# A change to a kernel

A Trainium2 kernel in raw Bass. Each change is traced through the code before it is run; then its result is given, and at the end why.

## The inputs

From the reference program:

~~~python
D_MODEL = 1024
BATCH = 1
SEQ = 512
DEPTH = 2
SSD_D_INNER = D_MODEL
SSD_HEADDIM = 64
SSD_HEADS = SSD_D_INNER // SSD_HEADDIM
SSD_GROUPS = 2
SSD_STATE = 128
SSD_CONV = 5
SSD_CHUNK = 128
MLSTM_D = D_MODEL
MLSTM_HEADS = 8
MLSTM_HEADDIM = MLSTM_D // MLSTM_HEADS
MLSTM_CHUNK = 128
GLA_HEADS = 4
GLA_DK = D_MODEL // 2
GLA_DV = D_MODEL
GLA_HEAD_DK = GLA_DK // GLA_HEADS
GLA_HEAD_DV = GLA_DV // GLA_HEADS
GLA_RANK = 16
GLA_TAU = 16.0
GLA_CHUNK = 64
FFN_DIM = 11 * D_MODEL // 4
FFN_CONV = 3
NORM_EPS = 1e-6
SSD_XBC = SSD_D_INNER + 2 * SSD_GROUPS * SSD_STATE
L0_SPLITS = (SSD_D_INNER, SSD_XBC, 2 * SSD_HEADS, MLSTM_D, MLSTM_D, MLSTM_D, MLSTM_D, 4 * MLSTM_HEADS)
L0_IN = sum(L0_SPLITS)
L0_MIX = SSD_D_INNER + MLSTM_D
L1_SPLITS = (GLA_DK, GLA_DK, GLA_DV, GLA_DV, 2 * GLA_RANK)
L1_IN = sum(L1_SPLITS)
N_EVEN_LAYERS = (DEPTH + 1) // 2
N_ODD_LAYERS = DEPTH // 2
DEPTH_2 = 1
N_HEADS_A = 8
N_KV_HEADS_A = 2
HEAD_DIM_A = 64
IDX_HEADS = 8
IDX_DIM = 64
def setup_inputs(seed=0):
    out = dict(first_inputs(seed))
    for name, value in second_inputs(seed + 1).items():
        if name != "x":
            out[name + "_2"] = value
    return out
def setup_inputs(seed=0):
    import zlib
    import numpy as np
    out = dict(_drawn_inputs(seed))
    spreads = {}
    factors = {'ab_ig_bias': 4.478,
     'g_mix_2': 3.355,
     'b_gate_2': 8.0,
     'g_qa_2': 7.997,
     'g_ka_2': 8.0,
     'g_idx_k_2': 6.44,
     'conv_b_2': 21.535,
     'ln_g_2': 13.498,
     'ln_b_2': 35.763,
     'g_mem_2': 8.0,
     'g_qm_2': 8.0,
     'g_km_2': 8.0,
     'b_rg_2': 64.0,
     'b_re_2': 54.226,
     'g_ffn_2': 5.93}
    for name, (base, spread) in spreads.items():
        noise = np.random.default_rng([zlib.crc32(name.encode()), seed]).standard_normal(out[name].shape)
        drawn = base * np.exp(spread * noise) if base else spread * noise
        out[name] = jnp.asarray(drawn.astype(out[name].dtype))
    for name, factor in factors.items():
        out[name] = (out[name] * factor).astype(out[name].dtype)
    return out
~~~

## The kernel

This version passes the check below. Parts that the changes do not touch are left out, as marked.

~~~python
from contextlib import ExitStack
import numpy as np
import concourse.bass as bass
from concourse import mybir
F32 = mybir.dt.float32
F32R = mybir.dt.float32r
U32 = mybir.dt.uint32
I32 = mybir.dt.int32
ALU = mybir.AluOpType
ACT = mybir.ActivationFunctionType
AX = mybir.AxisListType
P = 128
T = 512
NT = T // P
D = 1024
KD = D // P
BANK = 512
# ... lines 18 to 33 left out
GLA_H, GLA_DK, GLA_DV, GLA_RANK, GLA_TAU, GLA_L = 4, 128, 256, 16, 16.0, 64
# ... lines 35 to 44 left out
NE, EPG, NG, EF = 32, 8, 4, 256
# ... lines 46 to 57 left out
        self.sem, self.base = sem, 0
# ... lines 59 to 72 left out
    k.nc, k.A = nc, A
    seen = {}
    def sb(name, shape, dt=F32, to=ctx):
        seen[name] = seen.get(name, 0) + 1
        name = name if seen[name] == 1 else f"{name}_{seen[name]}"
        return to.enter_context(nc.sbuf_tensor(name, shape, dt))
    def signal(name):
        return Signal(ctx.enter_context(nc.semaphore(name)))
    k.new_count = signal
    k.ps = ctx.enter_context(nc.psum_tensor("ps", [P, NBANKS, BANK], F32))
# ... lines 83 to 85 left out
    k.ident = sb("ident", [P, P])
# ... lines 87 to 95 left out
    k.up_loaded = [signal("up_loaded0"), signal("up_loaded1")]
# ... lines 97 to 108 left out
    k.x_ready = signal("x_ready")
    k.w_hi_ready, k.w_lo_ready, k.h_hi_ready, k.h_lo_ready, k.products = (
        signal(name) for name in ("w_hi_ready", "w_lo_ready", "h_hi_ready", "h_lo_ready", "products"))
# ... lines 112 to 120 left out
    k.sb = signal("step_sb")
# ... lines 122 to 124 left out
def load_weights(k, sp, w, width=None):
    s = sum(k.asked) % 2
    tiles, cols = w.shape[0] // P, w.shape[1]
# ... lines 128 to 137 left out
    nc, A = k.nc, k.A
    rows = k.h[:, :, :].rearrange("p a b -> p (a b)")[:, 0:7 * P].rearrange("p (g c) -> p g c", g=7)
# ... lines 140 to 187 left out
        def _(dve):
            norm_rows(k, dve, k.x, xn, NT, rows_loaded)
        @block.scalar
        def _(act):
            for g, r, ap in plan:
                nc.scalar.dma_start(rows[r:r + ap.shape[0], g, :], ap).then_inc(k.param_loaded.sem, 16)
            norm_root(k, act, NT)
# ... lines 195 to 211 left out
        def _(pe):
            for g in range(7):
                nc.tensor.transpose(k.ps[:, g, 0:used[g]], rows[0:used[g], g, :],
                                    k.ident[0:used[g], 0:used[g]]).then_inc(k.acc_ready.sem, 1)
        @block.scalar
        def _(act):
            for g in range(7):
                act.wait_ge(*k.acc_ready(g + 1))
                nc.scalar.copy(k.pcol[:, g, 0:used[g]], k.ps[:, g, 0:used[g]])
    k.acc_ready.close(7)
def fill_wait(k, bank, passes):
    for _ in range(passes):
        k.nc.tensor.matmul(k.ps[:, bank, :], k.ident[:, :], k.brow[:, 0:BANK], start=True, stop=True)
def norm_rows(k, dve, src, xn, tiles, loaded=None):
# ... lines 226 to 242 left out
def norm_to_cm(k, src, gain, dst, xn, tiles=NT, rows_done=False, loaded=None):
# ... lines 244 to 256 left out
        def _(act):
            if not rows_done:
                norm_root(k, act, tiles)
            for c in range(0, KD, 2):
                act.wait_ge(*k.acc_ready(c + 1))
                nc.scalar.activation(dst[:, c, 0:width], k.ps[:, c, 0:width], ACT.Copy, scale=gain[:, c:c + 1])
# ... lines 263 to 278 left out
def rest(engine, lo, whole, hi):
    return engine.tensor_tensor(lo, whole, hi.bitcast(F32), ALU.subtract)
def product(nc, out, left, right, start, stop, **more):
    nc.tensor.matmul(out, left[0], right[0], start=start, stop=False, **more)
    nc.tensor.matmul(out, left[0], right[1], start=False, stop=False, **more)
    return nc.tensor.matmul(out, left[1], right[0], start=False, stop=stop, **more)
# ... lines 285 to 295 left out
    for j, (w, layout, _) in enumerate(jobs):
        first, cols = len(accs), w.shape[1]
# ... lines 298 to 335 left out
        j, rows, cols = pieces[p]
# ... lines 337 to 342 left out
        block = own.enter_context(nc.Block(no_gpsimd_drain=True))
# ... lines 344 to 426 left out
        def _(dve):
            for c in range(KD if pieces and fresh else 0):
                dve.wait_ge(*k.h_hi_ready(c + 1))
                rest(nc.vector, h_lo[:, c, :], src[:, c, 0:width], h_hi[:, c, :]).then_inc(k.h_lo_ready.sem, 1)
            if vector is not None:
                vector(dve)
        @block.gpsimd
        def _(pool):
            for p, (j, rows, cols) in enumerate(pieces):
                pool.wait_ge(*k.w_hi_ready(p + 1))
                rest(nc.gpsimd, part(w_lo, p), chunk(j)[:, rows, cols], part(w_hi, p)).then_inc(k.w_lo_ready.sem, 1)
            pool.drain()
# ... lines 439 to 449 left out
def project_out(k, lhs, tiles, w, gain, next_gain, after=(), scratch=None, x_back=None):
# ... lines 451 to 455 left out
    for _ in chunks:
# ... lines 457 to 478 left out
        block = own.enter_context(nc.Block(no_gpsimd_drain=True))
# ... lines 480 to 539 left out
            def result(t):
                if gain is not None:
                    act.wait_ge(*k.products(bulk + t + 1))
                    root_of(t, whole(t), ss, root, k.root_ready)
# ... lines 544 to 584 left out
    for signal in (k.w_hi_ready, k.w_lo_ready, k.h_hi_ready, k.h_lo_ready):
        signal.close(tiles)
    k.products.close(bulk + NT)
    for signal in (k.x_ready, k.mean_ready, k.turned_read):
        signal.close(NT)
    for signal in (k.norm_ready, k.acc_ready):
# ... lines 591 to 689 left out
        self.after, self.done = [], []
# ... lines 691 to 702 left out
        for p, (j, _, c1, _, n) in enumerate(self.pieces):
# ... lines 704 to 711 left out
        for _ in jobs:
# ... lines 713 to 716 left out
        j, c0, c1, cols, _ = self.pieces[p]
# ... lines 718 to 720 left out
        _, c0, c1, cols, _ = self.pieces[p]
# ... lines 722 to 731 left out
    def rest(self, dve, p):
        k = self.k
        dve.wait_ge(*k.w_hi_ready(p + 1))
        rest(k.nc.vector, self.part(1, p), self.raw(p), self.part(0, p)).then_inc(k.w_lo_ready.sem, 1)
    def group(self, pe, p, bank_free, between=None):
        k = self.k
        j, c0, c1, _, n = self.pieces[p]
# ... lines 739 to 763 left out
        def _(pe):
            for c in range(KD):
                for t in range(NT):
                    last = nc.tensor.transpose(k.ps[:, c, t * P:(t + 1) * P], xn[:, t, c * P:(c + 1) * P], k.ident[:, :])
                last.then_inc(k.acc_ready.sem, 1)
        @block.scalar
        def _(act):
            for c in range(KD):
                act.wait_ge(*k.acc_ready(c + 1))
                nc.scalar.activation(h_hi[:, c, :], k.ps[:, c, :], ACT.Copy, scale=gain[:, c:c + 1]).then_inc(k.h_hi_ready.sem, 1)
        @block.vector
        def _(dve):
            for c in range(KD):
                dve.wait_ge(*k.h_hi_ready(c + 1))
                nc.vector.scalar_tensor_tensor(out=h_lo[:, c, :], in0=k.ps[:, c, :], scalar=gain[:, c:c + 1], in1=h_hi[:, c, :].bitcast(F32),
                                               op0=ALU.mult, op1=ALU.subtract)
# ... lines 780 to 1411 left out
        def _(sp):
            for t in range(NT):
                sp.dma_start(o[:, t, :], o_dram[t * P:(t + 1) * P, :]).then_inc(k.param_loaded.sem, 16)
# ... lines 1415 to 1434 left out
        def _(pool):
            for n, (d, c) in enumerate(steps[2:], 2):
                pool.wait_ge(*k.vc(n - 1))
                nc.gpsimd.tensor_tensor(state_of(cst, d, c + 1 - 2 * d), state_of(cst, d, c), per_head(r.sold[:, d, c, :]), ALU.mult).then_inc(k.ga.sem, 1)
            pool.drain()
# ... lines 1440 to 1497 left out
def mlstm_mix(k, g, r, q_cm, k_cm, v, cst, hm, o, sq, ms, b, first_out):
# ... lines 1499 to 1501 left out
    NUM, S, SI, ARG = 0, 3, (4, 7), 5
# ... lines 1503 to 1509 left out
    with nc.Block(no_gpsimd_drain=True) as block:
        @block.sync
        def _(sp):
            load_weights(k, sp, first_out)
        @block.tensor
        def _(pe):
# ... lines 1516 to 1521 left out
            def rows(n):
# ... lines 1523 to 1636 left out
        def _(sp):
            for w in after:
                if callable(w):
                    w(sp)
                else:
                    load_weights(k, sp, w)
# ... lines 1643 to 1654 left out
        def _(act):
            nc.scalar.activation(root, ms, ACT.Sqrt, bias=k.eps[:, 0:1], scale=1.0 / W).then_inc(k.root_ready.sem, 1)
            for c in range(0, KD, 2):
                act.wait_ge(*k.acc_ready(c + 1))
                nc.scalar.activation(dst[:, c, :], k.ps[:, c, :], ACT.Copy, scale=gain[:, c:c + 1])
# ... lines 1660 to 1678 left out
    nc, A, sb = k.nc, k.A, k.alloc
# ... lines 1680 to 1779 left out
def load_up(k, sp, w, s, at):
    wt = w.rearrange("(t p) n -> p t n", p=P)
    for half in range(2):
        sp.dma_start(up_slot(k, s)[:, :, half, :], wt[:, :, bass.ds(at + half * FFN, P)]).then_inc(k.up_loaded[s].sem, 16)
# ... lines 1784 to 1790 left out
def ffn(k, layer, gain, next_gain, after):
# ... lines 1792 to 1801 left out
    for _ in chunks:
# ... lines 1803 to 1813 left out
        sem, base = signal(0)
# ... lines 1815 to 1820 left out
    def down_parts(n):
        at = [0, 4 * D, 7 * D, 10 * D, 13 * D][n % ROWS_HELD]
        rows, left = area[:, at:at + 2 * D], area[:, at + 2 * D:at + 3 * D]
# ... lines 1824 to 1835 left out
    with ExitStack() as own:
# ... lines 1837 to 1841 left out
        block = own.enter_context(nc.Block(no_gpsimd_drain=True))
# ... lines 1843 to 1860 left out
        def _(pe):
# ... lines 1862 to 1872 left out
            def tile(n, t):
                rows, left = down_parts(n)
# ... lines 1875 to 1878 left out
            def turned(t):
# ... lines 1880 to 1918 left out
        def _(act):
            def split(i, s):
                wait(act, k.up_loaded[s], i, 32, 32)
                for half in range(2):
                    nc.scalar.copy(up_part(0, s, half), up_slot(k, s)[:, :, half, :]).then_inc(k.w_hi_ready.sem, 1)
# ... lines 1924 to 1935 left out
            def split_down(n):
# ... lines 1937 to 1940 left out
                rows, left = down_parts(n)
# ... lines 1942 to 1947 left out
            def result(t):
                act.wait_ge(*k.products(FT + bulk + t + 1))
                root_of(t, whole(t), ss, root, k.root_ready)
# ... lines 1951 to 1969 left out
        def _(dve):
# ... lines 1971 to 1974 left out
            def down_remainders(n):
                rows, left = down_parts(n)
# ... lines 1977 to 1998 left out
            def place(i, s):
                return slice(2 * i + s, 2 * i + s + 1) if isinstance(i, int) else bass.ds(2 * i + s, 1)
            def result(t):
# ... lines 2002 to 2034 left out
    for signal in (k.sa, k.sb, k.va):
# ... lines 2036 to 2043 left out
    for signal in (k.root_ready, k.x_ready, k.mean_ready, k.turned_read):
        signal.close(NT)
    for signal in (k.norm_ready, k.acc_ready):
# ... lines 2047 to 2062 left out
def gla_stream(k, jobs, b):
    nc = k.nc
    H, W = GLA_H, GLA_DV
    S = 1.0 / GLA_TAU
# ... lines 2067 to 2097 left out
    with nc.Block(no_gpsimd_drain=True) as block:
# ... lines 2099 to 2134 left out
        def _(pe):
# ... lines 2136 to 2145 left out
            def decay(i):
# ... lines 2147 to 2152 left out
                rows = slice(32 * d, 32 * d + GLA_RANK)
# ... lines 2154 to 2164 left out
            def scores(h):
# ... lines 2166 to 2170 left out
                for d in range(2):
                    for t in range(NT):
                        last = nc.tensor.matmul(k.ps[:, 4 + d, tok(t)], b.kd[:, tile(d, h), tok(t)], b.q_in[:, tile(d, h), tok(t)], start=True, stop=True,
                                                skip_group_check=True)
                    last.then_inc(scored.sem, 1)
            def states(g):
# ... lines 2177 to 2180 left out
                for h, d, c, _ in moves(g):
                    rows = slice((c % 2) * GLA_L, (c % 2 + 1) * GLA_L)
# ... lines 2183 to 2247 left out
        def _(act):
            def evacuate(a):
# ... lines 2250 to 2253 left out
                if j < 2:
                    nc.scalar.copy(b.v[:, t, j * BANK:(j + 1) * BANK], st.bank(a)).then_inc(k.acc_free.sem, 1)
                else:
                    nc.scalar.activation(b.r[:, a - 16, :], st.bank(a), ACT.Silu).then_inc(k.acc_free.sem, 1)
# ... lines 2258 to 2267 left out
            nc.scalar.copy(b.glr_w[0], k.glr_raw[:, :, :]).then_inc(glr_hi.sem, 1)
            for c in range(KD):
                nc.scalar.copy(b.h_hi[:, c, :], k.h[:, c, :]).then_inc(k.h_hi_ready.sem, 1)
                if c in (2, 5):
                    st.cast(act, c // 3, 1)
            for p in range(NP + 1):
                if p + LA < NP:
                    st.cast(act, p + LA, 1)
                if p == 0:
                    act.wait_ge(*k.products(1))
                    nc.scalar.copy(b.glr[:, :], k.ps[0:GLR_W, 7, :]).then_inc(glr_ready.sem, 1)
# ... lines 2279 to 2307 left out
                if p in TURNS:
                    u = TURNS[p]
                    d, h = order[u]
                    act.wait_ge(*turned(u + 1))
                    nc.scalar.copy(b.kw[:, u, :], k.ps[:, 4 + u % 2, :]).then_inc(kwt_ready.sem, 1)
# ... lines 2313 to 2320 left out
        def _(dve):
# ... lines 2322 to 2387 left out
            rest(nc.vector, b.glr_w[1], k.glr_raw[:, :, :], b.glr_w[0]).then_inc(glr_lo.sem, 1)
            for c in range(KD):
                dve.wait_ge(*k.h_hi_ready(c + 1))
                rest(nc.vector, b.h_lo[:, c, :], k.h[:, c, :], b.h_hi[:, c, :]).then_inc(k.h_lo_ready.sem, 1)
# ... lines 2392 to 2438 left out
    nc, A, sb = k.nc, k.A, k.alloc
# ... lines 2440 to 2470 left out
def attends(k, causal, memory, s, pt):
    nc = k.nc
    A, M = causal, memory
# ... lines 2474 to 2477 left out
    first = {(kind.heads, t): min(n for n, u in enumerate(units) if u[0] is kind and u[1] == t) for kind in (A, M) for t in range(NT)}
# ... lines 2479 to 2481 left out
    A.at, M.at = 0, NT * A.heads
    A.bank, M.bank = lambda t: AV + t % 2, lambda t: MV
# ... lines 2484 to 2491 left out
    with nc.Block(no_gpsimd_drain=True) as block:
        @block.tensor
        def _(pe):
# ... lines 2495 to 2499 left out
            def turned(n):
# ... lines 2501 to 2572 left out
        def _(act):
            def out(n):
                kind, t, h = units[n]
                if kind is A:
# ... lines 2577 to 2579 left out
                    nc.scalar.copy(pt[:, n % 2, 0:kind.keys_of(t)], k.ps[:, TB + n % 2, 0:kind.keys_of(t)]).then_inc(k.sb.sem, 1)
# ... lines 2581 to 2602 left out
        def _(pe):
            for n, (src, dst, c) in enumerate(jobs):
                for t in range(NT):
                    last = nc.tensor.transpose(k.ps[:, n, t * P:(t + 1) * P], src[:, t, c * P:(c + 1) * P], k.ident[:, :])
                last.then_inc(k.pa.sem, 1)
        @block.scalar
        def _(act):
            for n in range(0, len(jobs), 2):
                _, dst, c = jobs[n]
                act.wait_ge(*k.pa(len(jobs) if dst is jobs[n][0] else n + 1))
                nc.scalar.copy(dst[:, c, :], k.ps[:, n, :])
        @block.vector
        def _(dve):
            for n in range(1, len(jobs), 2):
                _, dst, c = jobs[n]
                dve.wait_ge(*k.pa(len(jobs) if dst is jobs[n][0] else n + 1))
                nc.vector.tensor_copy(dst[:, c, :], k.ps[:, n, :])
# ... lines 2620 to 2626 left out
    half = HD // 2
# ... lines 2628 to 2651 left out
    for x, heads, _, at in groups:
# ... lines 2653 to 2673 left out
def turn_heads(k, rot, cm, index, padded, km, km_cm):
    nc = k.nc
    alone = [(PAIR_K + 2 * g + side, NQ + g, side) for g in range(NKV) for side in range(2)] + [(INDEX + PAIR_KI + side, QK_HEADS + NIDX, side) for side in range(2)]
    def turned(c):
# ... lines 2678 to 2680 left out
    tiles = PAIRS + MH
    with nc.Block(no_gpsimd_drain=True) as block:
        @block.gpsimd
        def _(pool):
            for n, (_, _, side) in enumerate(alone):
                last = nc.gpsimd.memset(padded[:, n, :, (1 - side) * HD:(2 - side) * HD], 0.0)
            last.then_inc(k.ga.sem, 1)
        @block.vector
        def _(dve):
# ... lines 2690 to 2692 left out
            for c in range(1, tiles, 2):
                dve.wait_ge(*k.pa(c + 1))
                nc.vector.tensor_copy(*turned(c)).then_inc(k.vb.sem, 1)
# ... lines 2696 to 2718 left out
        def _(act):
            for c in range(0, tiles, 2):
                act.wait_ge(*k.pa(c + 1))
                nc.scalar.copy(*turned(c)).then_inc(k.sa.sem, 1)
# ... lines 2723 to 2740 left out
        def _(act):
            for n, (t, h) in enumerate(units):
                act.wait_ge(*k.pa(n + 1))
                if n >= 4:
                    act.wait_ge(*k.va(n - 3))
                nc.scalar.activation(relu[:, n % 4, 0:(t + 1) * P], k.ps[:, n % 4, 0:(t + 1) * P], ACT.Relu, scale=HD ** -0.5).then_inc(k.sa.sem, 1)
# ... lines 2747 to 2773 left out
    tiles = range(1, NT)
    for step in range(TOPK // 8):
# ... lines 2776 to 2852 left out
def merge(k, branches, weights, gates, tmp, after, held):
    nc = k.nc
    NB = len(branches)
# ... lines 2856 to 2858 left out
    for _ in range(NB):
# ... lines 2860 to 2868 left out
    with ExitStack() as own:
# ... lines 2870 to 2875 left out
        block = own.enter_context(nc.Block(no_gpsimd_drain=True))
        @block.sync
        def _(sp):
            for n, w in enumerate([weights[2], after[0], after[1]]):
                sp.wait_ge(*k.w_lo_ready(CT * (n + 1)))
                load_weights(k, sp, w)
# ... lines 2882 to 2905 left out
        def _(dve):
            def remainders(p):
# ... lines 2908 to 2910 left out
                rest(nc.vector, w_lo[:, p % PIECES, :], raw(p), w_hi[:, p % PIECES, :]).then_inc(k.w_lo_ready.sem, 1)
# ... lines 2912 to 2933 left out
        def _(act):
            for p, (b, c) in enumerate(pieces):
# ... lines 2936 to 2940 left out
                nc.scalar.copy(w_hi[:, p % PIECES, :], raw(p)).then_inc(k.w_hi_ready.sem, 1)
# ... lines 2942 to 2958 left out
def mixers2(k, next_gain, after):
    nc, A, sb = k.nc, k.A, k.alloc
# ... lines 2961 to 2966 left out
    with ExitStack() as c:
# ... lines 2968 to 3044 left out
                def _(act):
                    nc.scalar.copy(va[:, :, :], att[:, :, VA0:VA0 + NKV * HD])
                    nc.scalar.copy(widx[:, :, :], att[:, :, WI0:WI0 + NIDX])
# ... lines 3048 to 3059 left out
        turned = scratch[:, 0:NT, :]
# ... lines 3061 to 3083 left out
def route(k, wr, r, rows, rows_dram, prefetch):
# ... lines 3085 to 3089 left out
    with nc.Block(no_gpsimd_drain=True) as block:
        @block.sync
        def _(sp):
            sp.dma_start(rows_dram.rearrange("(t p) d -> p t d", p=P), rows).then_inc(k.param_loaded.sem, 16)
            prefetch(sp)
            sp.wait_ge(*k.param_loaded(16))
        @block.gpsimd
        def _(pool):
            for e in range(NE):
                nc.gpsimd.memset(desc[:, e:e + 1], float(NE - e))
            pool.drain()
            nc.gpsimd.memset(r.bar[:, 0:1], 0.0).then_inc(k.ga.sem, 1)
            pool.drain()
        @block.tensor
        def _(pe):
            pe.wait_ge(*k.weights_loaded(32))
            for t in range(NT):
                for c in range(KD):
                    last = nc.tensor.matmul(k.ps[:, 0, t * n:(t + 1) * n], k.h[:, c, t * P:(t + 1) * P], wr[:, c, :], start=(c == 0), stop=(c == KD - 1),
                                            skip_group_check=True)
            last.then_inc(k.pa.sem, 1)
        @block.vector
        def _(dve):
            def first(out, values, top, w, fall):
# ... lines 3114 to 3163 left out
        def _(act):
            act.wait_ge(*k.va(1))
            nc.scalar.activation(ex[:, :, 0:NG], ex[:, :, 0:NG], ACT.Exp).then_inc(k.sa.sem, 1)
            act.wait_ge(*k.va(2))
            nc.scalar.activation(m2[:, :, :], m2[:, :, :], ACT.Exp).then_inc(k.sa.sem, 1)
# ... lines 3169 to 3171 left out
    k.sa.close(2)
    k.param_loaded.close(16)
    k.weights_loaded.close(32)
SLOTS = 2 * T
ROWS = 96
# ... lines 3177 to 3185 stand in the diff
            sp.dma_start(y_dram[NE * ROWS:, :].rearrange("(s p) d -> p s d", p=ROWS),
                         zeros[0:ROWS, :].rearrange("p (o d) -> p o d", o=1).to_broadcast([ROWS, NB - NE, D])).then_inc(y_zeroed, 16)
        @block.tensor
        def _(pe):
            ps = k.ps[:, 0, :]
# ... lines 3191 to 3196 left out
            nc.tensor.matmul(ps[:, (NT + 1) * NE:(NT + 1) * NE + 1], k.tri[0][:, :], k.ones[:, 0:1], start=True, stop=True,
                             skip_group_check=True).then_inc(k.pa.sem, 1)
# ... lines 3199 to 3203 left out
        def _(dve):
            nc.vector.memset(zeros[:, :], 0.0).then_inc(k.sa.sem, 1)
# ... lines 3206 to 3242 left out
            nc.vector.scalar_tensor_tensor(out=r.rank[:, :], in0=r.full[:, :], scalar=-float(ROWS), in1=r.rank[:, :], op0=ALU.mult, op1=ALU.add)
            dve.drain()
            nc.vector.tensor_tensor(r.block[:, :], r.block[:, :], r.full[:, :], ALU.add)
            dve.drain()
            nc.vector.scalar_tensor_tensor(out=r.row_f[:, :], in0=r.block[:, :], scalar=float(ROWS), in1=r.rank[:, :], op0=ALU.mult, op1=ALU.add)
# ... lines 3248 to 3254 stand in the diff
                nc.vector.tensor_scalar(r.is_block[:, n, :], r.iota[:, 0:NB], r.block[:, n:n + 1], r.token_id[:, n % NT:n % NT + 1], ALU.is_equal, ALU.mult)
            dve.drain()
            nc.vector.tensor_scalar(r.beyond[:, :], r.iota[:, 0:NB], -float(NE), None, ALU.add)
            nc.vector.scalar_tensor_tensor(out=r.own[:, :], in0=r.iota[:, 0:NB], scalar=float(NE), in1=r.iota[:, 0:NB], op0=ALU.is_lt, op1=ALU.mult)
            nc.vector.tensor_scalar(r.total[:, :], r.end[:, NE - 1:NE], float(NE), None, ALU.add)
            dve.drain()
            nc.vector.tensor_tensor(r.ended[:, :, :], spread(r.end.rearrange("p (o e) -> p o e", o=1), [P, NB, NE]),
                                    spread(r.beyond.rearrange("p (b o) -> p b o", o=1), [P, NB, NE]), ALU.is_le).then_inc(k.va.sem, 1)
# ... lines 3263 to 3265 left out
            nc.vector.tensor_tensor(r.expert_f[:, :, 0], r.expert_f[:, :, 0], r.own[:, :], ALU.add)
            nc.vector.tensor_scalar(r.pairs[:, :], r.iota[:, 0:NB // 2], 2.0, r.total[:, 0:1], ALU.mult, ALU.is_lt)
            dve.drain()
            nc.vector.tensor_reduce(r.count[:, :], r.pairs[:, 1:], AX.X, ALU.add)
            dve.drain()
# ... lines 3271 to 3277 stand in the diff
    k.sa.close(1)
def at_block(n, times=1, more=0):
    if isinstance(n, tuple):
        return n[0] * (2 * times) + (n[1] * times + more)
# ... lines 3282 to 3296 stand in the diff
        step(0)
        step(1)
        with engine.Fori(1, NB // 2 - 1) as i:
            with engine.If(i <= before):
                step((i, 0, NB))
                step((i, 1, NB))
        step((before, 2, 4))
        step((before, 3, 4))
    def later(n, d):
# ... lines 3306 to 3311 stand in the diff
            def expert_of(n):
# ... lines 3313 to 3320 stand in the diff
                return isinstance(n, tuple) and n[1] >= 2 and n[2] == 4
            def store(n):
                sp.wait_ge(e.y_ready, at_block(n, 1, 1))
# ... lines 3324 to 3342 stand in the diff
        def _(pool):
            def step(n):
                s = side(n)
                if not early(n, 2):
# ... lines 3347 to 3353 stand in the diff
        @block.tensor
        def _(pe):
            def turn_rows(n):
                s = side(n)
                pe.wait_ge(e.gathered[s], pair(n, 16))
# ... lines 3359 to 3377 stand in the diff
                pe.wait_ge(e.hid_split, at_block(n, 1, 1))
                if not early(n, 1):
                    pe.wait_ge(e.y_ready, at_block(n))
                for half in range(2):
                    for j in range(FTE):
                        last = product(nc, k.ps[0:ROWS, YB + half, :], [h[:, s, j * ROWS:(j + 1) * ROWS] for h in (e.hid_hi, e.hid_lo)],
                                       [w[:, s, j, half * BANK:(half + 1) * BANK] for w in (e.dn_hi, e.dn_lo)], j == 0, j == FTE - 1)
                last.then_inc(e.down_done, 1)
            def step(n):
                if inside(n, 1):
                    first(later(n, 1))
# ... lines 3389 to 3407 stand in the diff
                if not early(n, 2):
# ... lines 3409 to 3479 stand in the diff
    tiles = out.rearrange("o (t p) d -> p (o t) d", p=P)
    with nc.Block(no_gpsimd_drain=True) as block:
        @block.gpsimd
        def _(pool):
# ... lines 3484 to 3500 left out
        def _(sp):
            for t in range(NT):
                sp.wait_ge(*k.va(t + 1))
                sp.dma_start(tiles[:, t, :], k.x[:, t, :]).then_inc(k.param_loaded.sem, 16)
            sp.wait_ge(*k.param_loaded(16 * NT))
# ... lines 3506 to 3513 left out
def moe(k, out):
    nc, A, sb = k.nc, k.A, k.alloc
    with ExitStack() as c:
# ... lines 3517 to 3519 left out
        r.lg, r.ex, r.oneg, r.m1, r.m2, r.one1, r.one2, r.tmp, r.both = (
            sb("moe_" + name, [P, NT, w], to=c) for name, w in (("logits", NG + NE), ("ex", NG), ("group", NG), ("share1", 1), ("share2", 1),
                                                                ("one1", NE), ("one2", NE), ("tmp", 2), ("both", NE)))
# ... lines 3523 to 3525 left out
        r.blocks, r.end, r.start = (sb("moe_" + name, [P, NE], to=c) for name in ("blocks", "block_end", "block_start"))
        r.pick = sb("moe_pick", [P, 6, NT, NE], to=c)
        r.picked = sb("moe_picked", [P, 6, NT, 1], to=c)
        r.rank, r.block, r.full, r.row_f, r.over = (sb("moe_" + name, [P, 2 * NT], to=c) for name in ("rank", "block", "full", "row_f", "over"))
# ... lines 3530 to 3532 left out
        r.token_id = sb("moe_token_id", [P, NT], to=c)
# ... lines 3534 to 3537 left out
        r.expert = sb("moe_expert", [P, NB], I32, to=c)
        r.pairs = sb("moe_pairs", [P, NB // 2], to=c)
        r.count = sb("moe_count", [P, 1], to=c)
        r.before_last = sb("moe_before_last", [P, 1], I32, to=c)
# ... lines 3542 to 3562 stand in the diff
        rows_dram = nc.dram_tensor("normalised_rows", (T, D), F32, kind="Internal").ap()
# ... lines 3564 to 3573 stand in the diff
def build(nc, A, out):
    with ExitStack() as ctx:
        k = open_kernel(nc, ctx, A)
        k.ytmp = k.alloc("y_tmp", [P, NT, D])
# ... lines 3578 to 3586 left out
    half = HD // 2
# ... lines 3588 to 3604 left out
~~~

## The check

Each version is built for the chip and then run in the instruction-level simulator with its race detector on. The run must end, and the outputs must be finite and agree with the reference within bounds. A version can fail by a data race, a semaphore race, a deadlock, NaN or inf, wrong values, a read of memory that it has not written, or a refusal by the build. The simulator fills memory that was never written with NaN and refuses most reads of bytes that still belong to an earlier tile. The race detector takes semaphore waits and drains, with what follows from them, as order. Queue order serves between TensorE's matmuls and transposes, except in the row-tile case below; on another engine it does not order a compute instruction's write after an earlier compute instruction's read, whatever the distance. It also counts as data races, when nothing orders them, two engines on one PSUM bank and 32-partition quadrant, reads included; two matmuls from different row tiles of one tiling mode into one bank and quadrant; and two Pool instructions in which different Q7 cores both read or both write the same 16 partitions, the cores being counted from each operand's start partition. A wait on an engine's compute instruction covers its earlier compute instructions. Most reads of SBUF or PSUM bytes last written under another tensor's name are refused, padding included.

## Change 1, to the kernel above

~~~diff
--- before.py
+++ after.py
@@ -3177,9 +3177,19 @@
 MOST = -(-T // ROWS)
 NB = 2 * -(-(NE + SLOTS // ROWS) // 2)
 FTE = EF // P
-def place(k, r, zeros, y_dram, y_zeroed):
+WHOLE = 2
+SPLITS = (KD - WHOLE) // 2
+SPLIT_ROWS, WHOLE_ROWS = slice(0, SPLITS), slice(SPLITS, KD // 2)
+X_SPLIT = ((0, NT), (NT, KD - WHOLE))
+def up_rows(w):
+    return w.rearrange("e (t p b) n -> e p t (b n)", p=P, b=2)
+def place(k, r, zeros, rows, y_dram, y_zeroed):
     nc = k.nc
     with nc.Block(no_gpsimd_drain=True) as block:
+        @block.gpsimd
+        def _(pool):
+            nc.gpsimd.memset(rows, 0.0)
+            pool.drain()
         @block.sync
         def _(sp):
             sp.wait_ge(*k.sa(1))
@@ -3248,7 +3258,7 @@
             dve.drain()
             nc.vector.tensor_copy(r.row[:, :], r.row_f[:, :])
             for t in range(NT):
-                nc.vector.tensor_scalar(r.token_id[:, t:t + 1], ps[:, (NT + 1) * NE:(NT + 1) * NE + 1], float(t * P - 1), None, ALU.add)
+                nc.vector.tensor_scalar(r.token_id[:, t:t + 1], ps[:, (NT + 1) * NE:(NT + 1) * NE + 1], float(t * P - 1 - 2 * T), None, ALU.add)
             dve.drain()
             for n in range(2 * NT):
                 nc.vector.tensor_scalar(r.is_slot[:, n, :], r.iota[:, 0:ROWS], r.rank[:, n:n + 1], None, ALU.is_equal)
@@ -3271,7 +3281,7 @@
             nc.vector.tensor_scalar(r.before_last[:, :], r.count[:, :], -1.0, None, ALU.add)
             nc.vector.tensor_scalar(r.expert[:, :], r.expert_f[:, :, 0], float(NE - 1), None, ALU.min)
             dve.wait_ge(*k.pb(1))
-            nc.vector.tensor_copy(r.token[0:ROWS, :], k.ps[0:ROWS, 1, 0:NB])
+            nc.vector.tensor_scalar(r.token[0:ROWS, :], k.ps[0:ROWS, 1, 0:NB], float(2 * T), None, ALU.add)
     k.pa.close(1)
     k.va.close(1)
     k.pb.close(1)
@@ -3282,15 +3292,17 @@
     return n * times + more
 def experts(k, r, rows_dram, y_dram, up, dn, e):
     nc, A = k.nc, k.A
-    wu = A["w_up_2"][0].rearrange("e (t p) n -> e p t n", p=P)
+    wu = up_rows(A["w_up_2"][0])
     wd = A["w_down_2"][0].rearrange("e (t p) n -> e p t n", p=P)
-    XB, UB, YB = 0, 2, 4
+    XB, UB, YB, HB = 0, 2, 4, 6
     def side(n):
         return n[1] % 2 if isinstance(n, tuple) else n % 2
     def early(n, before):
         return not isinstance(n, tuple) and n < before
     def pair(n, per):
         return n[0] * per + (n[1] // 2 + 1) * per if isinstance(n, tuple) else (n // 2 + 1) * per
+    def pairs_before(n):
+        return n[0] * 16 + 16 * (n[1] // 2) if isinstance(n, tuple) else 16 * (n // 2)
     def pair_before_last(queue):
         return queue.value_load(r.before_last[0:1, 0:1], min_val=0, max_val=NB // 2 - 2)
     def each_block(engine, before, step):
@@ -3306,6 +3318,13 @@
         return (n[0], n[1] + d, n[2]) if isinstance(n, tuple) else n + d
     def inside(n, d):
         return n[1] + d < n[2] if isinstance(n, tuple) else n + d >= 0
+    def up_runs(ap):
+        return ap.rearrange("p (t b) n -> p t (b n)", b=2)
+    def turned_x(first, last):
+        half = first // NT
+        return k.ps[:, XB + half, (first % NT) * ROWS:(last - half * NT) * ROWS].rearrange("p (c m) -> p c m", m=ROWS)
+    def turned_hidden():
+        return k.ps[:, HB, 0:FTE * ROWS]
     with nc.Block(no_gpsimd_drain=True) as block:
         @block.sync
         def _(sp):
@@ -3313,8 +3332,8 @@
                 at = at_block(n)
                 one = r.expert[0:1, bass.ds(at, 1)] if isinstance(n, tuple) else r.expert[0:1, at:at + 1]
                 return nc.sync.value_load(one, min_val=0, max_val=NE - 1)
-            def load_up(n, expert):
-                sp.dma_start(up[side(n)], wu[bass.ds(expert, 1)].rearrange("o p t n -> p (o t) n")).then_inc(e.up_loaded[side(n)], 16)
+            def load_up(n, expert, tiles, signal):
+                sp.dma_start(up_runs(up[side(n)])[:, tiles, :], wu[bass.ds(expert, 1)].rearrange("o p t n -> p (o t) n")[:, tiles, :]).then_inc(signal[side(n)], 16)
             def load_down(n, expert):
                 sp.dma_start(dn[side(n)], wd[bass.ds(expert, 1)].rearrange("o p t n -> p (o t) n")).then_inc(e.down_loaded[side(n)], 16)
             def of_last_pair(n):
@@ -3324,19 +3343,22 @@
                 sp.dma_start(y_dram[bass.ds(at_block(n, ROWS), ROWS), :] if isinstance(n, tuple) else y_dram[n * ROWS:(n + 1) * ROWS, :],
                              e.y[0:ROWS, side(n), :]).then_inc(e.y_ended if of_last_pair(n) else e.y_stored[side(n)], 16)
             def step(n):
-                if inside(n, -1) and inside(n, 1):
-                    expert = expert_of(later(n, 1))
-                    sp.wait_ge(e.down_split, at_block(n))
-                    load_down(later(n, 1), expert)
-                if inside(n, 2):
+                more = inside(n, 2)
+                if more:
                     expert = expert_of(later(n, 2))
-                    sp.wait_ge(e.up_done, at_block(n, 1, 1))
-                    load_up(later(n, 2), expert)
-                if inside(n, -1):
-                    store(later(n, -1))
+                    sp.wait_ge(e.up_split, at_block(n, SPLITS, SPLITS))
+                    load_up(later(n, 2), expert, SPLIT_ROWS, e.up_loaded)
+                if inside(n, -2):
+                    store(later(n, -2))
+                if more:
+                    sp.wait_ge(e.whole_done, at_block(n, 1, 1))
+                    load_up(later(n, 2), expert, WHOLE_ROWS, e.whole_loaded)
+                    sp.wait_ge(e.down_split, at_block(n, 1, 1))
+                    load_down(later(n, 2), expert)
             before = pair_before_last(nc.sync)
             sp.wait_ge(e.y_zeroed, 16)
             each_block(sp, before, step)
+            store((before, 2, 4))
             store((before, 3, 4))
             sp.wait_ge(e.y_ended, 32)
         @block.gpsimd
@@ -3347,7 +3369,7 @@
                     pool.wait_ge(e.turned, at_block(n, 1, -1))
                 nc.gpsimd.tensor_copy(e.slot_token[0:ROWS, s:s + 1], r.token[0:ROWS, bass.ds(at_block(n), 1)] if isinstance(n, tuple) else r.token[0:ROWS, n:n + 1])
                 pool.drain()
-                nc.gpsimd.indirect_dma_start(e.rows[0:ROWS, s, :], None, rows_dram, bass.IndirectOffsetOnAxis(ap=e.slot_token[0:ROWS, s:s + 1], axis=0))\
+                nc.gpsimd.indirect_dma_start(e.rows[0:ROWS, s, :], None, rows_dram, bass.IndirectOffsetOnAxis(ap=e.slot_token[0:ROWS, s:s + 1], axis=0), bounds_check=T - 1, oob_is_err=False)\
                     .then_inc(e.gathered[s], 16)
             each_block(pool, pair_before_last(nc.gpsimd), step)
             pool.drain()
@@ -3359,19 +3381,32 @@
                 if not early(n, 1):
                     pe.wait_ge(e.x_ready, at_block(n))
                 for c in range(KD):
-                    last = nc.tensor.transpose(k.ps[:, XB + c // NT, (c % NT) * ROWS:(c % NT + 1) * ROWS], e.rows[0:ROWS, s, c * P:(c + 1) * P], k.ident[0:ROWS, 0:ROWS])
+                    features = e.rows[0:ROWS, s, (c // 2) * 2 * P:(c // 2 + 1) * 2 * P].rearrange("r (p b) -> r b p", b=2)[:, c % 2, :]
+                    last = nc.tensor.transpose(k.ps[:, XB + c // NT, (c % NT) * ROWS:(c % NT + 1) * ROWS], features, k.ident[0:ROWS, 0:ROWS])
                 last.then_inc(e.turned, 1)
             def first(n):
                 s = side(n)
+                out = k.ps[0:ROWS, UB + s, :]
                 pe.wait_ge(e.x_ready, at_block(n, 1, 1))
-                pe.wait_ge(e.up_loaded[s], pair(n, 16))
+                pe.wait_ge(e.whole_loaded[s], pair(n, 16))
                 if not early(n, 2):
                     pe.wait_ge(e.hidden, at_block(n, 1, -1))
-                for m in range(2 * FTE):
-                    for c in range(KD):
-                        last = nc.tensor.matmul(k.ps[:, UB + s, m * ROWS:(m + 1) * ROWS], up[s][:, c, m * P:(m + 1) * P], e.x[:, s, c, :],
-                                                start=(c == 0), stop=(c == KD - 1), skip_group_check=True)
-                last.then_inc(e.up_done, 1)
+                for c in range(WHOLE):
+                    last = nc.tensor.matmul(out, e.x_whole[:, s, c, :], up[s][:, KD - WHOLE + c, :], start=(c == 0), stop=False)
+                last.then_inc(e.whole_done, 1)
+                for q in range(SPLITS):
+                    pe.wait_ge(e.up_split, at_block(n, SPLITS, q + 1))
+                    for c in (2 * q, 2 * q + 1):
+                        last = product(nc, out, [x[:, s, c, :] for x in (e.x_hi, e.x_lo)], [w[:, c, :] for w in (e.up_hi, e.up_lo)], False, c == 2 * SPLITS - 1)
+                    last.then_inc(e.up_done, 1)
+            def turn_hidden(n):
+                s = side(n)
+                pe.wait_ge(e.hidden, at_block(n, 1, 1))
+                if not early(n, 1):
+                    pe.wait_ge(e.hid_split, at_block(n))
+                for j in range(FTE):
+                    last = nc.tensor.transpose(turned_hidden()[:, j * ROWS:(j + 1) * ROWS], e.hid[0:ROWS, s, j * P:(j + 1) * P], k.ident[0:ROWS, 0:ROWS])
+                last.then_inc(e.hid_turned, 1)
             def second(n):
                 s = side(n)
                 pe.wait_ge(e.down_split, at_block(n, 1, 1))
@@ -3389,19 +3424,43 @@
                 if inside(n, 2):
                     turn_rows(later(n, 2))
                 second(n)
+                if inside(n, 1):
+                    turn_hidden(later(n, 1))
             fill_wait(k, NBANKS - 1, 3)
             turn_rows(0)
             first(0)
             turn_rows(1)
+            turn_hidden(0)
             each_block(pe, pair_before_last(nc.tensor), step)
         @block.scalar
         def _(act):
+            def split_up(n, q):
+                s = side(n)
+                if q == 0:
+                    act.wait_ge(e.up_loaded[s], pair(n, 16))
+                if not early(n, 1):
+                    act.wait_ge(e.up_done, at_block(n, SPLITS, q + 1 - SPLITS))
+                nc.scalar.copy(e.up_hi[:, 2 * q:2 * q + 2, :], up[s][:, 2 * q:2 * q + 2, :]).then_inc(e.up_cast, 1)
+            def split_x(n):
+                s = side(n)
+                act.wait_ge(e.turned, at_block(n, 1, 1))
+                if not early(n, 2):
+                    act.wait_ge(e.up_done, at_block(n, SPLITS, -SPLITS))
+                for first, end in X_SPLIT:
+                    last = nc.scalar.copy(e.x_hi[:, s, first:end, :], turned_x(first, end))
+                last.then_inc(e.x_cast, 1)
             def silu(n):
                 s = side(n)
-                act.wait_ge(e.up_done, at_block(n, 1, 1))
+                act.wait_ge(e.up_done, at_block(n, SPLITS, SPLITS))
                 if not early(n, 2):
                     act.wait_ge(e.hidden, at_block(n, 1, -1))
-                nc.scalar.activation(e.silu[:, s, :], k.ps[:, UB + s, 0:FTE * ROWS], ACT.Silu).then_inc(e.silu_ready, 1)
+                nc.scalar.activation(e.silu[0:ROWS, s, :], k.ps[0:ROWS, UB + s, 0:EF], ACT.Silu).then_inc(e.silu_ready, 1)
+            def split_hidden(n):
+                s = side(n)
+                act.wait_ge(e.hid_turned, at_block(n, 1, 1))
+                if not early(n, 2):
+                    act.wait_ge(e.down_done, at_block(n, 1, -1))
+                nc.scalar.copy(e.hid_hi[:, s, :], turned_hidden()).then_inc(e.hid_cast, 1)
             def split_down(n):
                 s = side(n)
                 act.wait_ge(e.down_loaded[s], pair(n, 16))
@@ -3409,71 +3468,94 @@
                     act.wait_ge(e.down_done, at_block(n, 1, -1))
                 for j in range(FTE):
                     nc.scalar.copy(e.dn_hi[:, s, j, :], dn[s][:, j, :]).then_inc(e.down_cast, 1)
-            def split_hidden(n):
+            def result(n):
                 s = side(n)
-                act.wait_ge(e.hidden, at_block(n, 1, 1))
-                if not early(n, 2):
-                    act.wait_ge(e.down_done, at_block(n, 1, -1))
-                nc.scalar.copy(e.hid_hi[:, s, :], e.hid[:, s, :]).then_inc(e.hid_cast, 1)
-            def step(n):
-                s = side(n)
-                if inside(n, 1):
-                    silu(later(n, 1))
-                    split_hidden(later(n, 1))
                 act.wait_ge(e.down_done, at_block(n, 1, 1))
                 if not early(n, 2):
-                    act.wait_ge(e.y_stored[s], at_block_pairs(n))
+                    act.wait_ge(e.y_stored[s], pairs_before(n))
                 for half in range(2):
                     last = nc.scalar.copy(e.y[0:ROWS, s, half * BANK:(half + 1) * BANK], k.ps[0:ROWS, YB + half, :])
                 last.then_inc(e.y_ready, 1)
+            def step(n):
                 if inside(n, 1):
                     split_down(later(n, 1))
-            def at_block_pairs(n):
-                return n[0] * 16 + 16 * (n[1] // 2) if isinstance(n, tuple) else 16 * (n // 2)
+                if inside(n, 2):
+                    split_up(later(n, 2), 0)
+                    split_up(later(n, 2), 1)
+                if inside(n, 1):
+                    silu(later(n, 1))
+                if inside(n, 2):
+                    split_x(later(n, 2))
+                    split_up(later(n, 2), 2)
+                result(n)
+                if inside(n, 1):
+                    split_hidden(later(n, 1))
+            for q in range(SPLITS):
+                split_up(0, q)
+            split_x(0)
             split_down(0)
+            split_up(1, 0)
+            split_up(1, 1)
             silu(0)
+            split_x(1)
+            split_up(1, 2)
             split_hidden(0)
             each_block(act, pair_before_last(nc.scalar), step)
         @block.vector
         def _(dve):
+            def split_up(n, q):
+                s = side(n)
+                dve.wait_ge(e.up_cast, at_block(n, SPLITS, q + 1))
+                rest(nc.vector, e.up_lo[:, 2 * q:2 * q + 2, :], up[s][:, 2 * q:2 * q + 2, :], e.up_hi[:, 2 * q:2 * q + 2, :]).then_inc(e.up_split, 1)
             def columns(n):
                 s = side(n)
                 dve.wait_ge(e.turned, at_block(n, 1, 1))
                 if not early(n, 2):
-                    dve.wait_ge(e.up_done, at_block(n, 1, -1))
-                for half in range(2):
-                    c = slice(half * NT, (half + 1) * NT)
-                    last = nc.vector.tensor_copy(e.x[:, s, c, :], k.ps[:, XB + half, 0:NT * ROWS].rearrange("p (c m) -> p c m", c=NT))
+                    dve.wait_ge(e.up_done, at_block(n, SPLITS, -SPLITS))
+                dve.wait_ge(e.x_cast, at_block(n, 1, 1))
+                nc.vector.tensor_copy(e.x_whole[:, s, :, :], turned_x(KD - WHOLE, KD))
+                for first, end in X_SPLIT:
+                    last = rest(nc.vector, e.x_lo[:, s, first:end, :], turned_x(first, end), e.x_hi[:, s, first:end, :])
                 last.then_inc(e.x_ready, 1)
             def gated(n):
                 s = side(n)
                 dve.wait_ge(e.silu_ready, at_block(n, 1, 1))
                 if not early(n, 2):
-                    dve.wait_ge(e.hid_split, at_block(n, 1, -1))
-                nc.vector.tensor_tensor(e.hid[:, s, :], e.silu[:, s, :], k.ps[:, UB + s, FTE * ROWS:2 * FTE * ROWS], ALU.mult).then_inc(e.hidden, 1)
-            def split(n):
+                    dve.wait_ge(e.hid_turned, at_block(n, 1, -1))
+                nc.vector.tensor_tensor(e.hid[0:ROWS, s, :], e.silu[0:ROWS, s, :], k.ps[0:ROWS, UB + s, EF:2 * EF], ALU.mult).then_inc(e.hidden, 1)
+            def split_hidden(n):
+                s = side(n)
+                dve.wait_ge(e.hid_cast, at_block(n, 1, 1))
+                rest(nc.vector, e.hid_lo[:, s, :], turned_hidden(), e.hid_hi[:, s, :]).then_inc(e.hid_split, 1)
+            def split_down(n):
                 s = side(n)
                 for j in range(FTE):
                     dve.wait_ge(e.down_cast, at_block(n, FTE, j + 1))
                     last = rest(nc.vector, e.dn_lo[:, s, j, :], dn[s][:, j, :], e.dn_hi[:, s, j, :])
                 last.then_inc(e.down_split, 1)
-            def split_hidden(n):
-                s = side(n)
-                dve.wait_ge(e.hid_cast, at_block(n, 1, 1))
-                rest(nc.vector, e.hid_lo[:, s, :], e.hid[:, s, :], e.hid_hi[:, s, :]).then_inc(e.hid_split, 1)
             def step(n):
                 if inside(n, 1):
+                    split_down(later(n, 1))
+                if inside(n, 2):
+                    split_up(later(n, 2), 0)
+                    split_up(later(n, 2), 1)
+                if inside(n, 1):
                     gated(later(n, 1))
-                    split_hidden(later(n, 1))
                 if inside(n, 2):
                     columns(later(n, 2))
+                    split_up(later(n, 2), 2)
                 if inside(n, 1):
-                    split(later(n, 1))
+                    split_hidden(later(n, 1))
+            for q in range(SPLITS):
+                split_up(0, q)
             columns(0)
-            split(0)
+            split_down(0)
+            split_up(1, 0)
+            split_up(1, 1)
             gated(0)
+            columns(1)
+            split_up(1, 2)
             split_hidden(0)
-            columns(1)
             each_block(dve, pair_before_last(nc.vector), step)
 def combine(k, r, y_dram, picked, out):
     nc = k.nc
@@ -3542,21 +3624,24 @@
         r.token = sb("moe_token", [P, NB], I32, to=c)
         r.row_picked = [k.new_count(f"row_picked{n}").sem for n in range(2 * NT)]
         e = Kernel()
-        e.rows = sb("expert_rows", [P, 2, D], to=c)
-        e.x = sb("expert_x", [P, 2, KD, ROWS], to=c)
-        e.silu = sb("expert_silu", [P, 2, FTE * ROWS], to=c)
-        e.hid = sb("expert_hid", [P, 2, FTE * ROWS], to=c)
+        e.rows, e.y = (k.ytmp[:, 2 * n:2 * n + 2, :] for n in range(2))
+        e.x_hi, e.x_lo = (sb("expert_x_" + name, [P, 2, KD - WHOLE, ROWS], F32R, c) for name in ("hi", "lo"))
+        e.x_whole = sb("expert_x_whole", [P, 2, WHOLE, ROWS], to=c)
+        e.up_hi, e.up_lo = (sb("expert_up_" + name, [P, KD - WHOLE, BANK], F32R, c) for name in ("hi", "lo"))
+        flat_h = k.h[:, :, :].rearrange("p c t -> p (c t)")
+        e.silu, e.hid = (flat_h[:, n * 2 * EF:(n + 1) * 2 * EF].rearrange("p (s f) -> p s f", s=2) for n in range(2))
         e.dn_hi, e.dn_lo = (sb("expert_down_" + name, [P, 2, FTE, D], F32R, c) for name in ("hi", "lo"))
         e.hid_hi, e.hid_lo = (sb("expert_hid_" + name, [P, 2, FTE * ROWS], F32R, c) for name in ("hi", "lo"))
-        e.zeros = sb("zeros", [P, D], to=c)
-        e.y = sb("expert_y", [P, 2, D], to=c)
+        e.zeros = flat_h[:, 4 * EF:4 * EF + D]
         e.slot_token = sb("expert_slot_token", [P, 2], I32, to=c)
-        e.up_loaded, e.down_loaded, e.gathered, e.y_stored = (
-            [k.new_count(f"{name}{s}").sem for s in range(2)] for name in ("expert_up_loaded", "expert_down_loaded", "rows_gathered", "y_stored"))
+        e.up_loaded, e.whole_loaded, e.down_loaded, e.gathered, e.y_stored = (
+            [k.new_count(f"{name}{s}").sem for s in range(2)] for name in ("expert_up_loaded", "expert_whole_loaded", "expert_down_loaded", "rows_gathered", "y_stored"))
         e.y_zeroed, e.y_ended = (k.new_count(name).sem for name in ("y_zeroed", "y_ended"))
-        e.turned, e.x_ready, e.up_done, e.silu_ready, e.hidden, e.down_cast, e.down_split, e.hid_cast, e.hid_split, e.down_done, e.y_ready = (
-            k.new_count(name).sem for name in ("rows_turned", "columns_ready", "up_done", "silu_ready", "hidden_ready", "down_cast", "down_split", "hidden_cast",
-                                               "hidden_split", "down_done", "y_ready"))
+        e.turned, e.x_cast, e.x_ready, e.up_cast, e.up_split, e.whole_done, e.up_done, e.silu_ready, e.hidden, e.hid_turned = (
+            k.new_count(name).sem for name in ("rows_turned", "columns_cast", "columns_ready", "up_cast", "up_split", "whole_done", "up_done", "silu_ready",
+                                               "hidden_ready", "hidden_turned"))
+        e.down_cast, e.down_split, e.hid_cast, e.hid_split, e.down_done, e.y_ready = (
+            k.new_count(name).sem for name in ("down_cast", "down_split", "hidden_cast", "hidden_split", "down_done", "y_ready"))
         down = sb("moe_down", [P, 2, FTE, D], to=c)
         up = [k.ring[:, s, :].rearrange("p (t n) -> p t n", t=KD) for s in range(2)]
         dn = [down[:, s, :, :] for s in range(2)]
@@ -3564,10 +3649,11 @@
         y_dram = nc.dram_tensor("expert_results", (NB * ROWS, D), F32, kind="Internal").ap()
         def first_experts(sp):
             for n in range(2):
-                sp.dma_start(up[n], A["w_up_2"][0][n].rearrange("(t p) n -> p t n", p=P)).then_inc(e.up_loaded[n], 16)
+                for tiles, signal in ((SPLIT_ROWS, e.up_loaded), (WHOLE_ROWS, e.whole_loaded)):
+                    sp.dma_start(up[n].rearrange("p (t b) n -> p t (b n)", b=2)[:, tiles, :], up_rows(A["w_up_2"][0])[n][:, tiles, :]).then_inc(signal[n], 16)
                 sp.dma_start(dn[n], A["w_down_2"][0][n].rearrange("(t p) n -> p t n", p=P)).then_inc(e.down_loaded[n], 16)
         route(k, wr, r, k.ytmp[:, :, :], rows_dram, first_experts)
-        place(k, r, e.zeros, y_dram, e.y_zeroed)
+        place(k, r, e.zeros, e.rows, y_dram, e.y_zeroed)
         experts(k, r, rows_dram, y_dram, up, dn, e)
         picked = k.ring[:, :, :].rearrange("p s n -> p (s n)").rearrange("p (n d) -> p n d", n=2 * NT)
         combine(k, r, y_dram, picked, out)
~~~

### Trace

1. Hunks in order.
 - Constants and `place`: WHOLE=2, SPLITS=3, `up_rows`; new Pool memset of `rows`.
 - `token_id` gains -2T; `r.token` gains +2T in place of a copy.
 - `experts` head: `wu` layout, HB=6, `pairs_before`, `up_runs`, `turned_x`, `turned_hidden`.
 - SP: up load in two parts on `up_loaded` and `whole_loaded`; `load_down` two blocks ahead; stores two blocks late.
 - Pool: gather with `bounds_check=T-1, oob_is_err=False`.
 - PE: strided transposes; up product with x stationary into `ps[0:ROWS, UB+s, :]`; `turn_hidden` into bank 6.
 - ACT, DVE: `split_up`, `split_x`, reordered steps.
 - `moe`: `e.rows`, `e.y` in `k.ytmp`; silu, hid, zeros in `k.h`; seven more semaphores; prefetch in two parts.

2. Token indices. A filled slot sums to token-1024, an empty one to 0. After `float(2 * T)` these become token (0..511) and 1024. All are exact fp32 integers. Index 1024 exceeds `T - 1` = 511 and is dropped, so its row keeps old bytes. Are those bytes written? `nc.gpsimd.memset(rows, 0.0)` fills both slots on 128 partitions in `place`, then `pool.drain()` and the block end come before the first gather. Later stale rows hold older gathered rows, which are finite. Empty slots' results are not meant to be picked. Closed.

3. `k.ytmp` reuse. `route` stores it to `rows_dram` on SP, and `sp.wait_ge(*k.param_loaded(16))` ends that block before the memset. Slot reuse: the gather of block n waits `e.turned` >= n-1, so block n-2 is turned. Views of one tensor keep the tensor's name.

4. `k.h` reuse. It holds 8*512 = 4096 columns: silu 0:512, hid 512:1024, zeros 1024:2048. Is the zeroing DMA still reading when `experts` starts? It may be, but only columns 1024:2048, which no instruction in `experts` writes. The route matmuls read `k.h` in an earlier block and signal `k.pa`, closed before `place`. Closed.

5. Feature order. `(t p b)` puts DRAM row 256t+2p+b on partition p, chunk 2t+b. The transpose for chunk c takes `[:, c % 2, :]` of `"r (p b) -> r b p"` inside block c//2: feature 256(c//2)+2p+c%2. They agree. b and n merge, b having stride 512 and n extent 512. SPLIT_ROWS 0:3 gives chunks 0-5, WHOLE_ROWS 3:4 gives chunks 6-7, matching `KD - WHOLE + c`. The prefetch uses the same mapping.

6. Up product. lhsT is [128,96], rhs [128,512], out 96x512 fp32, exactly one bank. Only c=0 of the whole part has start; the rest passes `False`, and stop falls at c=5. Could another group's start clear this one? Other groups use banks 0,1,4,5,6 and the other UB bank; per the Trainium skill's PSUM page a start clears only its own bank and quadrants. `silu` takes columns 0:256, the gate 256:512, as the former m=0,1 and 2,3 did.

7. `turned_x`: (0,4) is bank 0, 0:384; (4,6) bank 1, 0:192; (6,8) bank 1, 192:384. Do ACT and DVE meet in one bank? `dve.wait_ge(e.x_cast, at_block(n, 1, 1))` puts DVE after ACT. PE's next turn waits `e.x_ready` >= n, which follows both. x slot reuse waits up_done >= 3(n-1), so block n-2 is consumed, whole part included.

8. `up_hi`/`up_lo` are single-buffered. ACT's `split_up(n,q)` waits up_done >= 3n+q-2. For n=1, q=0 that is 1, block 0's first piece; for n=2, q=2 it is 6, all of block 1. DVE follows through up_cast 3n+q+1. DVE's read of old `up_hi` precedes PE's use through up_split, hence precedes ACT's overwrite. Ordered.

9. Raw buffers. The load for n+2 waits up_split >= 3n+3 for chunks 0-5 (ACT and DVE finished), whole_done >= n+1 for chunks 6-7, and down_split >= n+1 for dn. Each next DMA on a side's semaphore is issued after the previous one was consumed, so no partial count can satisfy its wait.

10. Hidden path. PE writes bank 6 after `hidden` >= n+1 and hid_split >= n; ACT reads after hid_turned, DVE after hid_cast. `gated(n)` waits hid_turned >= n-1 before rewriting hid slot s. ACT waits down_done >= n-1 for hid_hi, and DVE's hid_lo inherits that through hid_cast. UB+s is rewritten after hidden >= n-1, which follows silu and gate. Each VectorE subtraction has one PSUM input; Pool has no PSUM operand. Transposed columns j*96 with features 128j+p match the down layout.

11. First trips, deadlock test.
 - Prelude: ACT splits block 0 and casts x(0); DVE follows; PE runs first(0), then turn_rows(1).
 - ACT split_up(1,0) needs up_done 1, available inside first(0). silu(0) needs 3. split_x(1) needs turned 2, which PE reaches before `turn_hidden(0)`.
 - DVE reaches gated(0) without needing turned 2; hidden 1 frees turn_hidden(0); split_hidden(0) follows.
 - Step 0: SP loads up(2) after up_split 3. PE first(1) uses up_split 4-6. ACT split_up(2,0) waits up_done 4; silu(1) 6. turn_rows(2) follows first(1); second(0) has down_split 1 and hid_split 1; result(0) then releases y_ready 1. `turn_hidden(1)` is after second(0), and ACT's split_hidden(1) is after result(0). No cycle.

12. Could ACT's result(2) stall on y_stored[0] >= 16? SP step 2 issues store(0) after up_split 9 and y_ready 1. up_split 9 comes from DVE step 0. SP step 1 before it needs whole_done 2 and down_split 2, also met early. In a middle pair i=10, result of block 20 needs y_stored[0] >= 160: ten stores, blocks 0..18. Store(18) is in SP step 20 and needs up_split 63, made by DVE step 18. Free.

13. Last pair, before=19: blocks 40 and 41. (19,1,NB)+2 still loads block 41; (19,2,4)+2 is outside. Steps store (19,0,4) and (19,1,4), blocks 38 and 39, on y_stored; their n[1] is below 2. Then blocks 40 and 41 raise y_ended to 32. result(40) waits 16*19+16 = 320, twenty stores, blocks 0..38. result(41) covers side 1 likewise. All stores are awaited before `combine`.

14. Space. Removed: 8192+6144+1536+1536+4096+8192 = 29,696 bytes per partition. Added: 9216+1536+24,576 = 35,328. Growth is 5632 bytes; the total cannot be formed from the printed lines. Seven semaphores are added, against a limit whose use elsewhere is left out.

15. Weighing. Every new buffer has an ordered reader and writer, the counts meet on first, middle and last trips, and layouts agree. The riskiest new access is the strict reuse of single-buffered `up_hi`, closed by `act.wait_ge(e.up_done, at_block(n, SPLITS, q + 1 - SPLITS))`. What remains is the unseen space and semaphore totals. The forecast is a pass.

Verdict before the run: it passes the check (chance of passing: 82 in 100).

### Result

The version passed the check. It also gave the right result on a Trainium2 chip.

## Why change 1 passed

A near version failed with a data race:

~~~text
PsumBankConflict: PSUM bank conflict (core 0): Activation READ(ps) and the earlier DVE READ(ps) both use PSUM bank 1, partitions 0-31, and nothing orders them: the earlier instruction is DVE instruction #2007 and engine Activation is only synchronized with DVE instructions through #2003.
Prior Instruction I-17005 : DVE TensorCopy wait:S[rows_turned]>=1 out=[dt.float32@expert_x_whole_set:[[384, 128], [1, 192]]] in=[dt.float32@ps_set+704:[[4096, 128], [1, 192]]] 
Current Instruction I-16795 : ACT TensorCopy out=[dt.float32r@expert_x_hi_set+384:[[1152, 128], [1, 192]]] in=[dt.float32@ps_set+512:[[4096, 128], [1, 192]]]  update:S[columns_cast]++1
~~~

From that version to this one:

~~~diff
--- before.py
+++ after.py
@@ -3513,6 +3513,6 @@
                 if not early(n, 2):
                     dve.wait_ge(e.up_done, at_block(n, SPLITS, -SPLITS))
+                dve.wait_ge(e.x_cast, at_block(n, 1, 1))
                 nc.vector.tensor_copy(e.x_whole[:, s, :, :], turned_x(KD - WHOLE, KD))
-                dve.wait_ge(e.x_cast, at_block(n, 1, 1))
                 for first, end in X_SPLIT:
                     last = rest(nc.vector, e.x_lo[:, s, first:end, :], turned_x(first, end), e.x_hi[:, s, first:end, :])
~~~

The place most easily broken is PSUM bank 1, which ACT and DVE both read in the new column split. ACT's `split_x` copies chunks 4 and 5 from `turned_x(4, 6)`, and DVE's `columns` copies chunks 6 and 7 into `e.x_whole`. The columns are disjoint, 0:192 and 192:384, but the bank and its quadrants are the same. `dve.wait_ge(e.x_cast, at_block(n, 1, 1))` stands before DVE's first read, so ACT has finished both copies by then. PE's next transposes wait on `e.x_ready`, which DVE raises last, so the next ACT read also follows DVE.

The near version issued `nc.vector.tensor_copy(e.x_whole[:, s, :, :], turned_x(KD - WHOLE, KD))` before that wait, behind `wait:S[rows_turned]>=1` only. Its message names that pair: DVE reading `ps_set+704` (512 + 192) and ACT reading `ps_set+512`, bank 1, with no order. Moving the wait up one line orders them.

The deciding rule is in the message and the check's text: two engines on one bank and quadrant conflict, reads included. The Trainium skill's PSUM page says the same of the chip, with ScalarE and VectorE reads at disjoint columns.

The trace in hindsight. The forecast was right. Step 7 decided it: it asked whether ACT and DVE meet in one bank and closed that with the `x_cast` wait, the very line the near version had too late. Step 15 ranked the reuse of `up_hi` as riskier, though the near version broke at step 7's access.

No step's conclusion is found false, but two sentences are loose. Step 6's list of banks leaves out bank 7, where `fill_wait(k, NBANKS - 1, 3)` runs before the first block; a start there clears nothing in the UB banks. Step 10's "Each VectorE subtraction has one PSUM input" holds for `x_lo` and `hid_lo`; those for `up_lo` and `dn_lo` have none, which is also allowed. The growth in step 14 recounts to 35,328 - 29,696 = 5632 bytes, and seven semaphores are added.

The result settles step 14's doubt: both the space and the semaphores suffice. Steps 2 and 4 leaned on left-out lines, for the empty slots' results and for the layout of `k.h`; the pass agrees with both.

To carry over. When one engine's evacuation of a PSUM tile is split between two engines, check that the wait between them stands before the second engine's first read of any shared bank and quadrant, even where the columns are disjoint and both only read.
